# Sample-token convolution in the feed-forward phase: per-sequence windows moved into the `raw`/`conv` rows, with the staging copies on the scalar engine

A Trainium2 kernel in raw Bass, reviewed for correctness before it was run.

## The reference

~~~python
import math
import jax, jax.numpy as jnp
from jax import lax
import numpy as np
D_MODEL = 1024
BATCH = 1
SEQ = 2048
DEPTH = 1
DEC_BATCH = 8
DEC_SEQ = 4
PAST_LEN = 8192
PAGE_SIZE = 128
HEAD_DIM = 64
D_SB = D_MODEL // 2
H_SB = D_SB // HEAD_DIM
CH_MLP = 128
D_MLP = D_MODEL - D_SB
G_MLP = D_MLP // CH_MLP
D_MIX = D_SB + D_MLP
D_IN = 3 * D_SB + 2 * D_MLP
CHUNK = 128
Q_BLOCK = 128
D_FF = 2816
CONV_W = 3
N_MOD = 6
SB_BIAS_INIT = -8.0
EPS = 1e-6
kernel_name = 'hymba_style_stickbreak_gmlp_convffn_step'
def rms_norm(x, g):
    xf = x.astype(jnp.float32)
    y = xf * lax.rsqrt(jnp.mean(xf * xf, axis=-1, keepdims=True) + EPS)
    return (y * g.astype(jnp.float32)).astype(x.dtype)
def _sb_block(q_blk, qpos_blk, k, v, k_pos, sb_bias):
    z = jnp.einsum('bqhd,bkhd->bhqk', q_blk.astype(jnp.float32), k.astype(jnp.float32)) * (HEAD_DIM ** -0.5)
    z = z + sb_bias.astype(jnp.float32)[None, :, None, None]
    mask = k_pos[None, :] < qpos_blk[:, None]
    log1m = jnp.where(mask, jax.nn.log_sigmoid(-z), 0.0)
    suffix = lax.cumsum(log1m, axis=3, reverse=True)
    between = jnp.concatenate([suffix[..., 1:], jnp.zeros_like(suffix[..., :1])], axis=-1)
    a = jnp.where(mask, jnp.exp(jax.nn.log_sigmoid(z) + between), 0.0)
    return jnp.einsum('bhqk,bkhd->bqhd', a, v.astype(jnp.float32)).astype(v.dtype)
def stick_breaking(q, k, v, q_pos, k_pos, sb_bias):
    b, tq, h, dh = q.shape
    qb = min(Q_BLOCK, tq)
    nb = -(-tq // qb)
    pad = nb * qb - tq
    qp = jnp.pad(q, ((0, 0), (0, pad), (0, 0), (0, 0)))
    pp = jnp.pad(q_pos, (0, pad))
    qs = qp.reshape(b, nb, qb, h, dh).transpose(1, 0, 2, 3, 4)
    ps = pp.reshape(nb, qb)
    out = lax.map(lambda a: _sb_block(a[0], a[1], k, v, k_pos, sb_bias), (qs, ps))
    out = out.transpose(1, 0, 2, 3, 4).reshape(b, nb * qb, h, dh)
    return out[:, :tq]
def chunk_spatial_gate(u, vn, w_s, b_s):
    b, t, g, c = u.shape
    nc = -(-t // CHUNK)
    pad = nc * CHUNK - t
    vp = jnp.pad(vn, ((0, 0), (0, pad), (0, 0), (0, 0))).reshape(b, nc, CHUNK, g, c)
    causal = jnp.tril(jnp.ones((CHUNK, CHUNK), dtype=bool))
    w = jnp.where(causal[None], w_s, 0.0)
    mixed = jnp.einsum('gts,bnsgc->bntgc', w, vp) + b_s.T[None, None, :, :, None]
    mixed = mixed.reshape(b, nc * CHUNK, g, c)[:, :t]
    return u * mixed
def decoder_layer(x, c, past_k, past_v, conv_buf, q_pos, k_pos,
                  norm1_g, norm2_g, w_ada, b_ada, w_in, q_norm_g, k_norm_g, sb_bias, v_norm_g,
                  w_s, b_s, w_out, w_up, conv_w, conv_b, w_down):
    bsz, t, _ = x.shape
    mod = (jax.nn.silu(c) @ w_ada + b_ada).reshape(bsz, N_MOD, 1, D_MODEL)
    shift1, scale1, gate1, shift2, scale2, gate2 = [mod[:, i] for i in range(N_MOD)]
    h = rms_norm(x, norm1_g) * (1 + scale1) + shift1
    proj = h @ w_in
    q, k, v, u, vg = jnp.split(proj, [D_SB, 2 * D_SB, 3 * D_SB, 3 * D_SB + D_MLP], axis=-1)
    q = rms_norm(q.reshape(bsz, t, H_SB, HEAD_DIM), q_norm_g)
    k = rms_norm(k.reshape(bsz, t, H_SB, HEAD_DIM), k_norm_g)
    v = v.reshape(bsz, t, H_SB, HEAD_DIM)
    if past_k is None:
        k_all, v_all = k, v
    else:
        k_all = jnp.concatenate([past_k.astype(k.dtype), k], axis=1)
        v_all = jnp.concatenate([past_v.astype(v.dtype), v], axis=1)
    o_sb = stick_breaking(q, k_all, v_all, q_pos, k_pos, sb_bias).reshape(bsz, t, D_SB)
    u = jax.nn.gelu(u).reshape(bsz, t, G_MLP, CH_MLP)
    vn = rms_norm(jax.nn.gelu(vg).reshape(bsz, t, G_MLP, CH_MLP), v_norm_g)
    o_mlp = chunk_spatial_gate(u, vn, w_s, b_s).reshape(bsz, t, D_MLP)
    x = x + gate1 * (jnp.concatenate([o_sb, o_mlp], axis=-1) @ w_out)
    h2 = rms_norm(x, norm2_g) * (1 + scale2) + shift2
    up = h2 @ w_up
    buf = jnp.concatenate([conv_buf.astype(up.dtype), up], axis=1)
    conv = conv_b + sum(conv_w[i] * buf[:, i:i + t] for i in range(CONV_W))
    g_ff, v_ff = jnp.split(conv, 2, axis=-1)
    x = x + gate2 * ((jax.nn.silu(g_ff) * v_ff) @ w_down)
    return x, k, v, vn, buf[:, -(CONV_W - 1):]
def setup_inputs(seed: int = 0) -> dict:
    key = jax.random.key(seed)
    ks = jax.random.split(key, 24)
    n_pages = PAST_LEN // PAGE_SIZE
    n_used = DEC_BATCH * n_pages
    n_pool = n_used + (n_used + 3) // 4
    nrm = jax.random.normal
    f32 = jnp.float32
    return {
        'x_prompt': nrm(ks[0], (BATCH, SEQ, D_MODEL), f32),
        'x_sample': nrm(ks[1], (DEC_BATCH, DEC_SEQ, D_MODEL), f32),
        'c_prompt': nrm(ks[2], (BATCH, D_MODEL), f32),
        'c_sample': nrm(ks[3], (DEC_BATCH, D_MODEL), f32),
        'cache_k': nrm(ks[4], (DEPTH, n_pool, PAGE_SIZE, H_SB, HEAD_DIM), f32),
        'cache_v': nrm(ks[5], (DEPTH, n_pool, PAGE_SIZE, H_SB, HEAD_DIM), f32),
        'state_conv': nrm(ks[6], (DEPTH, DEC_BATCH, CONV_W - 1, 2 * D_FF), f32),
        'page_table': jax.random.permutation(ks[7], n_pool)[:n_used].reshape(DEC_BATCH, n_pages).astype(jnp.int32),
        'norm1_g': 1.0 + 0.02 * nrm(ks[8], (DEPTH, D_MODEL), f32),
        'norm2_g': 1.0 + 0.02 * nrm(ks[9], (DEPTH, D_MODEL), f32),
        'w_ada': 0.5 * D_MODEL ** -0.5 * nrm(ks[10], (DEPTH, D_MODEL, N_MOD * D_MODEL), f32),
        'b_ada': 0.02 * nrm(ks[11], (DEPTH, N_MOD * D_MODEL), f32),
        'w_in': D_MODEL ** -0.5 * nrm(ks[12], (DEPTH, D_MODEL, D_IN), f32),
        'q_norm_g': 1.0 + 0.02 * nrm(ks[13], (DEPTH, HEAD_DIM), f32),
        'k_norm_g': 1.0 + 0.02 * nrm(ks[14], (DEPTH, HEAD_DIM), f32),
        'sb_bias': SB_BIAS_INIT + 0.5 * nrm(ks[23], (DEPTH, H_SB), f32),
        'v_norm_g': 1.0 + 0.02 * nrm(ks[15], (DEPTH, G_MLP, CH_MLP), f32),
        'w_s': CHUNK ** -0.5 * nrm(ks[16], (DEPTH, G_MLP, CHUNK, CHUNK), f32),
        'b_s': 1.0 + 0.1 * nrm(ks[17], (DEPTH, G_MLP, CHUNK), f32),
        'w_out': D_MIX ** -0.5 * nrm(ks[18], (DEPTH, D_MIX, D_MODEL), f32),
        'w_up': D_MODEL ** -0.5 * nrm(ks[19], (DEPTH, D_MODEL, 2 * D_FF), f32),
        'conv_w': CONV_W ** -0.5 * nrm(ks[20], (DEPTH, CONV_W, 2 * D_FF), f32),
        'conv_b': 0.02 * nrm(ks[21], (DEPTH, 2 * D_FF), f32),
        'w_down': D_FF ** -0.5 * nrm(ks[22], (DEPTH, D_FF, D_MODEL), f32),
    }
def reference(x_prompt, x_sample, c_prompt, c_sample, cache_k, cache_v, state_conv, page_table,
              norm1_g, norm2_g, w_ada, b_ada, w_in, q_norm_g, k_norm_g, sb_bias, v_norm_g,
              w_s, b_s, w_out, w_up, conv_w, conv_b, w_down):
    bp, tp, _ = x_prompt.shape
    db, ts, _ = x_sample.shape
    n_pages = page_table.shape[1]
    past_len = n_pages * PAGE_SIZE
    pos_p = jnp.arange(tp, dtype=jnp.int32)
    qpos_s = past_len + jnp.arange(ts, dtype=jnp.int32)
    kpos_s = jnp.arange(past_len + ts, dtype=jnp.int32)
    zero_buf = jnp.zeros((bp, CONV_W - 1, 2 * D_FF), x_prompt.dtype)
    yp, ys = x_prompt, x_sample
    kp_l, vp_l, ks_l, vs_l, gv_l, cp_l, cs_l = [], [], [], [], [], [], []
    for l in range(DEPTH):
        weights = (norm1_g[l], norm2_g[l], w_ada[l], b_ada[l], w_in[l], q_norm_g[l], k_norm_g[l],
                   sb_bias[l], v_norm_g[l], w_s[l], b_s[l], w_out[l], w_up[l], conv_w[l], conv_b[l],
                   w_down[l])
        yp, kp, vp, _, cbp = decoder_layer(yp, c_prompt, None, None, zero_buf, pos_p, pos_p, *weights)
        past_k = cache_k[l][page_table].reshape(db, past_len, H_SB, HEAD_DIM)
        past_v = cache_v[l][page_table].reshape(db, past_len, H_SB, HEAD_DIM)
        ys, ksn, vsn, gvs, cbs = decoder_layer(ys, c_sample, past_k, past_v, state_conv[l],
                                               qpos_s, kpos_s, *weights)
        kp_l.append(kp); vp_l.append(vp); ks_l.append(ksn); vs_l.append(vsn)
        gv_l.append(gvs); cp_l.append(cbp); cs_l.append(cbs)
    k_prompt = jnp.stack(kp_l)
    v_prompt = jnp.stack(vp_l)
    k_sample = jnp.stack(ks_l)
    v_sample = jnp.stack(vs_l)
    gmlp_v_sample = jnp.stack(gv_l)
    conv_prompt = jnp.stack(cp_l)
    conv_sample = jnp.stack(cs_l)
    return (yp, ys, k_prompt, v_prompt, k_sample, v_sample, gmlp_v_sample, conv_prompt, conv_sample)
_drawn_inputs = setup_inputs
def setup_inputs(seed=0):
    import zlib
    import numpy as np
    out = dict(_drawn_inputs(seed))
    spreads = {}
    factors = {'cache_k': 8.0,
     'cache_v': 8.0,
     'norm1_g': 2.974,
     'norm2_g': 8.318,
     'q_norm_g': 8.0,
     'k_norm_g': 7.886,
     'sb_bias': 4.58,
     'v_norm_g': 8.252,
     'b_s': 3.68,
     'conv_b': 8.0}
    for name, (base, spread) in spreads.items():
        noise = np.random.default_rng([zlib.crc32(name.encode()), seed]).standard_normal(out[name].shape)
        drawn = base * np.exp(spread * noise) if base else spread * noise
        out[name] = __import__('jax').numpy.asarray(drawn.astype(out[name].dtype))
    for name, factor in factors.items():
        out[name] = (out[name] * factor).astype(out[name].dtype)
    return out
~~~

## The kernel before

This version passed the check below.

Parts that the change does not touch are left out, as marked.

~~~python
import concourse.bass as bass
from concourse import mybir
from contextlib import ExitStack
F32 = mybir.dt.float32
BF16 = mybir.dt.bfloat16
I32 = mybir.dt.int32
ALU = mybir.AluOpType
ACT = mybir.ActivationFunctionType
AX = mybir.AxisListType
P = 128
D = 1024
KT = D // P
SEQ = 2048
NSEQ, TS = 8, 4
S = NSEQ * TS
H, HD = 8, 64
DSB = H * HD
HP = H // 2
G = 4
DIN = 3 * DSB + 2 * G * P
DFF = 2816
FT = DFF // P
NPAGE = 64
CT = 512
NCH = SEQ // CT
TT = CT // P
EPS = 1e-6
NEG = -1.0e30
QK_SCALE = HD ** -0.5
IN_COLUMNS = {"u": 3 * DSB, "g": 4 * DSB, "q": 0, "k": DSB, "v": 2 * DSB}
def next_inputs(nc, sem, ctx):
    return {"w": ctx.enter_context(nc.sbuf_tensor("in_w", [P, KT, DIN], F32)),
            "hT": ctx.enter_context(nc.sbuf_tensor("in_hT", [P, 2, KT, 2 * P], F32)),
            "hs": ctx.enter_context(nc.sbuf_tensor("in_hs", [P, KT, S], F32)),
            "w_loaded": {kind: sem("in_w_loaded_" + kind) for kind in IN_COLUMNS},
            "sq": ctx.enter_context(nc.sbuf_tensor("in_sq", [P, 2 * DSB], F32)), "rs": ctx.enter_context(nc.sbuf_tensor("in_rs", [P, 2 * P], F32)),
            "cT": ctx.enter_context(nc.sbuf_tensor("in_cT", [P, KT, 32], F32)),
# ... lines 38 to 45 left out
def prepare(nc, sem, a, k, nxt):
    with ExitStack() as ctx:
        def sb(name, shape, dt=F32):
            return ctx.enter_context(nc.sbuf_tensor(name, shape, dt))
# ... lines 50 to 57 left out
        pT = ctx.enter_context(nc.psum_tensor("prep_pT", [P, 2, 512], F32))
        pMod = ctx.enter_context(nc.psum_tensor("prep_pMod", [P, 512], F32))
# ... lines 60 to 65 left out
        pS = ctx.enter_context(nc.psum_tensor("prep_pS", [P, 512], F32))
# ... lines 67 to 205 left out
def constants(nc, ctx):
    def sb(name, shape, dt=F32):
        return ctx.enter_context(nc.sbuf_tensor("k_" + name, shape, dt))
# ... lines 209 to 216 left out
def input_constants(nc, ctx):
    def sb(name, shape, dt=F32):
        return ctx.enter_context(nc.sbuf_tensor("k_" + name, shape, dt))
    return {"wsT": sb("wsT", [P, G, P]), "wd": sb("wd", [S, G, S]), "qg": sb("qg", [P, 1]), "kg": sb("kg", [P, HD]),
            "vg": sb("vg", [P, G, P]), "bs": sb("bs", [P, G]), "bs_s": sb("bs_s", [2 * S, G])}
IN_KINDS = "ugqkv"
NPAIR = SEQ // (2 * P)
LATE = 2 + NSEQ + 4 * TS
SAMPLE = -1
# ... lines 226 to 287 left out
IN_EVENTS = with_conditioning(in_events())
IN_AT = ordinals(IN_EVENTS)
IN_PRODUCTS = [event[1:] for event in IN_EVENTS if event[0] == "mul"]
IN_UNITS = list(dict.fromkeys((p, kind) for p, kind, part in IN_PRODUCTS))
IN_ADDED = [product for product in IN_PRODUCTS if product[2] in (2, 7, 3)]
IN_TAKEN = [product for product in IN_PRODUCTS if product not in IN_ADDED]
# ... lines 294 to 302 left out
IN_EARLIER = last_users(IN_PRODUCTS, lambda product: in_bank(*product))
SAMPLE_ROW = {"g": 0, "u": 32, "q": 64, "v": 96, "k": 0}
TURNS_OF = [event[1:] + (t,) if event[0] == "turn" else (event[1], "mix", t) for event in IN_EVENTS if event[0] in ("turn", "mix")
            for t in range(1 if event[1] == SAMPLE else 2)]
TURN_AT = {turn: n + 1 for n, turn in enumerate(TURNS_OF)}
# ... lines 308 to 310 left out
TURN_EARLIER = last_users(TURNS_OF, turn_bank)
COPIES = [event[1:] + (t,) for event in IN_EVENTS if event[0] == "copy" for t in range(1 if event[1] == SAMPLE else 2)]
COPY_AT = {turn: n + 1 for n, turn in enumerate(COPIES)}
GROUP_ORDER = list(dict.fromkeys(p for p, kind in IN_UNITS))
# ... lines 315 to 317 left out
def project_in(nc, sem, a, k, nxt, dr, out):
    with ExitStack() as ctx:
        def sb(name, shape, dt=F32):
            return ctx.enter_context(nc.sbuf_tensor("in_" + name, shape, dt))
# ... lines 322 to 329 left out
        pB = [ctx.enter_context(nc.psum_tensor(f"in_pB{n}", [P, 512], F32)) for n in range(4)]
        pX = [ctx.enter_context(nc.psum_tensor(f"in_pX{n}", [P, 512], F32)) for n in range(2)]
        pS = ctx.enter_context(nc.psum_tensor("in_pS", [P, 512], F32))
        pM = ctx.enter_context(nc.psum_tensor("in_pM", [P, 512], F32))
# ... lines 334 to 453 left out
        def _(pe):
# ... lines 455 to 504 left out
            for event in IN_EVENTS:
# ... lines 506 to 545 left out
                elif name == "turn":
                    p, use = which
                    R = size(p)
# ... lines 549 to 562 left out
        def _(act):
# ... lines 564 to 613 left out
            for event in IN_EVENTS:
# ... lines 615 to 666 left out
                elif name == "copy":
                    p, use = which
                    R = size(p)
# ... lines 670 to 691 left out
        def _(dve):
# ... lines 693 to 699 left out
            for event in IN_EVENTS:
# ... lines 701 to 712 left out
                elif name == "tdiff":
# ... lines 714 to 717 left out
                    for i, (into, one, two) in enumerate(((T3, B22, B12), (B12, B12, B11), (T2, B22, B12), (T4, B21, T2))):
                        if i:
                            dve.wait_ge(diffs_ready, n + i)
                        dve.tensor_tensor(into, one, two, ALU.subtract).then_inc(diffs_ready, 1)
                elif name == "invert":
                    p = which[0]
# ... lines 724 to 726 left out
                    if p == SAMPLE:
                        dve.wait_ge(inverted, IN_AT[event])
                        dve.tensor_tensor(hs[:], hs[:], rs[:, 0:S].unsqueeze(1).to_broadcast([P, KT, S]), ALU.mult).then_inc(hs_ready, 1)
                        h4 = hs[:].rearrange("p t (b s) -> p t b s", s=TS)
                        for n, (by, op) in enumerate(((k["gain"][:, 0, :, 1:9], ALU.mult), (k["mod"][:, 0:KT, 1:9], ALU.add))):
                            dve.wait_ge(hs_ready, n + 1)
                            dve.tensor_tensor(h4, h4, by.unsqueeze(3).to_broadcast([P, KT, NSEQ, TS]), op).then_inc(hs_ready, 1)
                elif name == "reduce":
                    p, kind = which
# ... lines 736 to 741 left out
                elif name == "hnorm":
# ... lines 743 to 751 left out
                    tile = raw[kind][at, 0:tiles(p), :].rearrange("p n (h e) -> p (n h) e", e=e)
                    dve.tensor_tensor(tile, tile, hrstd[at, 0:n].unsqueeze(2).to_broadcast([R, n, e]), ALU.mult).then_inc(normed, 1)
                elif name == "om":
                    p, R = which[0], size(which[0])
# ... lines 756 to 761 left out
                    for t in range(tiles(p)):
                        dve.wait_ge(turn_done, TURN_AT[p, "mix", t])
                        for g in range(G):
                            at = rows_at(p, "u")
                            u = tile_of(p, "u", t)[:, g * P:g * P + P]
                            ins = dve.scalar_tensor_tensor(u, pX[turn_bank((p, "mix", t))][at, g * P:g * P + P], bs[at, g:g + 1], u, ALU.add, ALU.mult)
                        ins.then_inc(om_ready, 1)
        @block.gpsimd
        def _(pool):
            for event in IN_EVENTS:
                name, *which = event
                if name == "fold":
                    pool.wait_ge(squared, nth("nsq", *which))
                    pool.tensor_tensor(sq[:, 0:4 * P], sq[:, 0:4 * P], sq[:, 4 * P:8 * P], ALU.add).then_inc(folded, 1)
                    pool.wait_ge(folded, 2 * IN_AT[event] - 1)
                    pool.tensor_tensor(sq[:, 0:2 * P], sq[:, 0:2 * P], sq[:, 2 * P:4 * P], ALU.add).then_inc(folded, 1)
                elif name == "scale":
                    p = which[0]
                    pool.wait_ge(inverted, IN_AT["invert", p])
                    for half in range(2):
                        tile = hT[:, p % 2, halfk * half:halfk * half + halfk, :]
                        pool.tensor_tensor(tile, tile, rs[:].unsqueeze(1).to_broadcast([P, halfk, 2 * P]), ALU.mult).then_inc(scaled, 1)
                elif name == "sums":
                    p = which[0]
# ... lines 786 to 788 left out
                    if p:
                        pool.wait_ge(prod_done, prod((p - 1, "k", 3)))
                    pool.tensor_tensor(S1, A21, A22, ALU.add).then_inc(sums_ready, 1)
                    pool.tensor_tensor(S3, A11, A21, ALU.subtract).then_inc(sums_ready, 1)
                    pool.wait_ge(sums_ready, 4 * p + 1)
# ... lines 794 to 796 left out
                elif name == "gain":
                    p, kind = which
                    R = size(p)
# ... lines 800 to 804 left out
                    else:
                        tile = raw["g"][0:R, 0:tiles(p), :]
                        by = k["vg"][0:R].rearrange("p g c -> p (g c)").unsqueeze(1).to_broadcast([R, tiles(p), DSB])
                    pool.tensor_tensor(tile, tile, by, ALU.mult).then_inc(gained, 1)
KC = 512
NQ = SEQ // P
LAG = 3
RS = 6
PAIRS = 2
LEFT_ROWS = 4
# ... lines 815 to 824 left out
def attend_prompt(nc, sem, a, k, dr, out, sa):
    steps = attention_plan()
    NS, NROW = len(steps), PAIRS * NQ
    TURNS = HP // PAIRS
# ... lines 829 to 841 left out
    with ExitStack() as ctx:
        def sb(name, shape, dt=F32):
            return ctx.enter_context(nc.sbuf_tensor("at_" + name, shape, dt))
# ... lines 845 to 851 left out
        pZ = ctx.enter_context(nc.psum_tensor("at_pZ", [P, 2, 2, KC], F32))
        pW = ctx.enter_context(nc.psum_tensor("at_pW", [P, 2, KC], F32))
        pO = ctx.enter_context(nc.psum_tensor("at_pO", [P, 512], F32))
        any_one = ctx.enter_context(nc.psum_tensor("at_one", [P, 512], F32))[:, 0:1]
# ... lines 856 to 940 left out
        def _(act):
            def move(it, t):
                c = KC - (steps[t][4] - steps[t][3])
                act.wait_ge(wT_done, 2 * (NS * it + t) + 2 + 2 * RS)
                act.activation(wT[:, t % 2, 1, c:KC], pW[:, 1, c:KC], ACT.Copy).then_inc(wT_read[1], 1)
            act.sem_inc(stop_ready, 2)
            act.sem_inc(o_copied, 2)
            act.sem_inc(wT_read[1], 1)
            with act.Fori(0, TURNS) as it:
                for s in range(NS + LAG + 1):
                    if s < NS:
# ... lines 952 to 957 left out
                        for into, sign, scale, ready in ((go, 1, -QK_SCALE, go_ready), (stop, 0, QK_SCALE, stop_ready)):
                            for e in range(2):
                                ins = act.activation(into[:, s % RS, e, c:KC], pZ[:, s % 2, e, c:KC], ACT.Sigmoid, scale=scale,
                                                     bias=bias[:, sign, 2 * p + e:2 * p + e + 1])
                                if ready is go_ready or e == 1:
                                    ins.then_inc(ready, 1)
                            if ready is go_ready and s >= LAG:
                                move(it, s - LAG)
                    elif s - LAG < NS:
                        move(it, s - LAG)
                    if 0 <= s - LAG - 1:
                        t = s - LAG - 1
                        p, n, i, lo, hi = steps[t]
                        if lo == 0:
                            act.wait_ge(av_done, NS * it + t + 1)
                            if n % NQ == 0:
                                act.wait_ge(oT_stored[p], 16 * it + 16)
                            act.activation(oT[:, p, i * P:(i + 1) * P], pO[:, 0:P], ACT.Copy).then_inc(o_copied, 1)
        @block.vector
        def _(dve):
# ... lines 978 to 985 left out
            with dve.Fori(0, TURNS) as it:
                dve.wait_ge(stop_ready, NS * it + 2)
                dve.tensor_scalar(bias[:], k["bias"][:, :, bass.ds(2 * PAIRS * it, 2 * PAIRS)], 1.0, None, ALU.mult).then_inc(bias_ready, 1)
                for s in range(NS + LAG):
                    if s >= LAG:
# ... lines 991 to 994 left out
                    if s < NS:
# ... lines 996 to 1000 left out
                        for e in range(2):
# ... lines 1002 to 1004 left out
                            dve.tensor_tensor_scan(left[:, e, x0:x1][:, ::-1], go[:, r, e, c:KC][:, ::-1], other, first,
                                                   ALU.mult, ALU.bypass).then_inc(left_ready, 1)
        @block.gpsimd
        def _(pool):
            with pool.Fori(0, TURNS) as it:
                for s, (p, n, i, lo, hi) in enumerate(steps):
                    c, (x0, x1) = KC - (hi - lo), span(s)
                    pool.wait_ge(stop_ready, NS * it + s + 3)
                    for e in range(2):
                        pool.wait_ge(left_ready, 2 * (NS * it + s) + e + 1)
                        w = stop[:, s % RS, e, c:KC]
                        pool.tensor_tensor(w, w, left[:, e, x0 + 1:x1 + 1], ALU.mult).then_inc(w_ready, 1)
SG = NSEQ // 2
PG = 2
MSTEPS = NPAGE // PG
UNITS = PG * SG
ZC = PG * P
NSTEP = 2 * MSTEPS
SCORE, WEIGH, MOVE, SUM = range(4)
class SampleAttention:
# ... lines 1025 to 1138 left out
    def act_gates(self, act, c0, z):
        act.activation(self.go[:, c0:ZC], z, ACT.Sigmoid, scale=-QK_SCALE, bias=self.k["bias_s"][:, 1:2]).then_inc(self.go_ready, 1)
        act.activation(self.stop[:, c0:ZC], z, ACT.Sigmoid, scale=QK_SCALE, bias=self.k["bias_s"][:, 0:1]).then_inc(self.stop_ready, 1)
    def dve_inputs(self, dve):
        dve.memset(self.zero[:], 0.0).then_inc(self.filled, 1)
# ... lines 1144 to 1147 left out
        for hp in range(HP):
            for e in range(2):
                r, at = slice(HD * e, HD * e + HD), TS * (2 * hp + e)
                ins = dve.tensor_copy(self.q[r, :, hp, at:at + TS], self.qraw[r, hp, :].rearrange("p (b s) -> p b s", s=TS))
        ins.then_inc(self.q_ready, 1)
    def dve_new(self, dve):
        for g in range(2):
# ... lines 1155 to 1158 left out
    def dve_weights(self, dve, Z, g, c0):
# ... lines 1160 to 1162 left out
        dve.tensor_tensor_scan(back(left, c0, ZC), back(self.go, c0, ZC), back(self.go, c0, ZC), left[:, ZC:ZC + 1],
                               ALU.mult, ALU.bypass).then_inc(self.left_ready, 1)
        dve.wait_ge(self.left_ready, Z + 1)
        dve.wait_ge(self.stop_ready, Z + 1)
        dve.tensor_tensor(self.stop[:, c0:ZC], self.stop[:, c0:ZC], left[:, c0 + 1:ZC + 1], ALU.mult).then_inc(self.w_ready, 1)
    def dve_move(self, dve, r, n, g):
        dve.tensor_copy(self.wT[r, 0:n, :].rearrange("p j q -> p (j q)"), self.pZ[g][r, ZC:ZC + n * P]).then_inc(self.wT_read, 1)
# ... lines 1170 to 1182 left out
    def dve_end(self, dve):
        for g in range(2):
            dve.wait_ge(self.sumT_done, g + 1)
            for hp in range(HP):
                for e in range(2):
                    r, at = slice(HD * e, HD * e + HD), TS * (2 * hp + e)
                    src = self.pZ[g][r, hp * P:(hp + 1) * P].rearrange("p (b c) -> p b c", b=SG)[:, :, at:at + TS]
                    ins = dve.tensor_copy(self.o[r, hp, SG * g:SG * g + SG, :], src)
            ins.then_inc(self.o_ready, 1)
RING = 3
HT = 16
CW = CT + S
OUT, UP, DOWN = "out", "up", "down"
HALVES = KT // 2
def unit_order():
    units = [(OUT, p, 0) for p in range(HALVES)]
    after = {f: [(DOWN, f - 10, 0)] for f in range(10, 14)}
    after.update({18: [(DOWN, 0, 1)], 19: [(DOWN, 1, 1)], 21: [(DOWN, 2, 1), (DOWN, 3, 1)] + [(DOWN, p, 2) for p in range(HALVES)]})
    for f in range(FT):
        units += [(UP, f, 0)] + after.get(f, [])
    return units
UNIT = unit_order()
NU = len(UNIT)
AT_UNIT = {unit: j for j, unit in enumerate(UNIT)}
PLAIN = {j: n for n, j in enumerate(j for j, unit in enumerate(UNIT) if unit[0] != UP)}
# ... lines 1208 to 1227 left out
PRODUCTS = product_order()
NPROD = len(PRODUCTS)
PROD_AT = {jp: n + 1 for n, jp in enumerate(PRODUCTS)}
TAKEN = [(j, p) for j, p in PRODUCTS if UNIT[j][0] == UP and p in (1, 4, 6, 5)]
ADDED = [jp for jp in PRODUCTS if jp not in TAKEN]
TAKE_AT = {jp: n + 1 for n, jp in enumerate(TAKEN)}
ADD_AT = {jp: n + 1 for n, jp in enumerate(ADDED)}
DIFFS = [(UP, 0), (DOWN, 0), (DOWN, 1), (DOWN, 2), (OUT, 0)]
DIFF_AT = {key: 4 * n for n, key in enumerate(DIFFS)}
FOLDS = 2 * (HALVES - 1) - 1
SLOT_UNITS = [sum(1 for j in range(NU) if j % RING == r) for r in range(RING)]
# ... lines 1239 to 1285 left out
STEPS = [range(0, 23), range(23, 45), range(45, NSTEP), ()]
PLANS = [chunk_plan(c, STEPS[c]) for c in range(NCH)]
def finish_layer(nc, sem, a, k, dr, out, sa):
    with ExitStack() as ctx:
        sb = lambda name, shape, dt=F32: ctx.enter_context(nc.sbuf_tensor("ff_" + name, shape, dt))
        w = sb("w", [P, RING, 2 * D])
        act_in = sb("act_in", [P, KT, CW])
        diff = {kind: sb("diff_" + kind, [P, 3, HALVES, CW // 2]) for kind in (UP, DOWN)}
        sums = sb("sums", [P, 2, 3, D // 2])
        x = sb("x", [P, KT, CW])
        hidden = sb("hidden", [P, HT, CW])
        rs = sb("rs", [P, CW])
        raw = sb("raw", [P, 2, 2, CW + 2])
        conv = sb("conv", [P, 2, 2, CW])
        halo = sb("halo", [P, 2, 2 * FT])
        spare = sa.kpage[:].rearrange("p j s d -> p (j s d)")
        halo_s = spare[:, 0:2 * NSEQ * 2 * FT].rearrange("p (f b r) -> p f b r", f=2 * FT, b=NSEQ)
        at = 2 * NSEQ * 2 * FT
        ring_s = spare[:, at:at + 2 * 2 * 6 * NSEQ].rearrange("p (n h b s) -> p n h b s", n=2, h=2, b=NSEQ)
        at += 2 * 2 * 6 * NSEQ
        part_s = spare[:, at:at + 2 * 2 * S].rearrange("p (n h q) -> p n h q", n=2, h=2)
        pB = [ctx.enter_context(nc.psum_tensor(f"ff_pB{n}", [P, 512], F32)) for n in range(4)]
        in_loaded, ins_loaded = sem("ff_in_loaded"), sem("ff_in_sample_loaded")
        x_loaded, y_stored = [sem(f"ff_x_loaded{p}") for p in range(HALVES)], [sem(f"ff_y_stored{p}") for p in range(HALVES)]
        w_loaded = [sem(f"ff_w_loaded{r}") for r in range(RING)]
        prod_done, taken, added = sem("ff_product_done"), sem("ff_product_taken"), sem("ff_product_added")
        squared, summed, rooted, inverted = sem("ff_squared"), sem("ff_summed"), sem("ff_rooted"), sem("ff_inverted")
        scaled_dve, scaled_pool, h_ready, hs_ready = sem("ff_scaled_dve"), sem("ff_scaled_pool"), sem("ff_h_ready"), sem("ff_h_sample_ready")
        sums_ready, diffs_ready = sem("ff_sums_ready"), sem("ff_diffs_ready")
        halo_zero, halo_in, halo_out, convolved = sem("ff_halo_zero"), sem("ff_halo_in"), sem("ff_halo_out"), sem("ff_convolved")
        tapped, sig_done, silu_ready, hid_ready = (sem("ff_" + n) for n in ("tapped", "sig_done", "silu_ready", "hid_ready"))
        squared_dve, folded, gated_s = sem("ff_squared_dve"), sem("ff_folded"), sem("ff_gated_sample")
        near_in, halo_s_out = sem("ff_near_in"), sem("ff_halo_sample_out")
        st_loaded, st_stored, part_ready = sem("ff_st_loaded"), sem("ff_st_stored"), sem("ff_part_ready")
        def width(c):
            return CW if c == NCH - 1 else CT
        def prod(c, j, p):
            return NPROD * c + PROD_AT[j, p]
        def ups(c, f):
            return FT * c + f
        def diffs_made(c, kind, g, n):
            if kind == OUT:
                c -= 1
            return 4 + 4 * len(DIFFS) * c + DIFF_AT[kind, g] + n
        def drained(eng, c, j, p):
            if (j, p) in TAKE_AT:
# ... lines 1332 to 1340 left out
        def moving_of(c, kind, g):
            W, H = width(c), width(c) // 2
# ... lines 1343 to 1355 left out
        def prompt_half(c, half):
            H = width(c) // 2
# ... lines 1358 to 1364 left out
        def _(sp):
            cat = dr["catT"].rearrange("(r p) q -> p r q", p=P)
            sp.dma_start(act_in[:, :, 0:CT], cat[:, :, 0:CT]).then_inc(in_loaded, 16)
            for c in range(NCH - 1):
                for N in STEPS[c]:
# ... lines 1370 to 1372 left out
            sa.sp_store(sp)
            sp.dma_start(act_in[:, :, CT:CW], cat[:, :, SEQ:SEQ + S]).then_inc(ins_loaded, 16)
            sp.dma_start(halo_s.rearrange("p f b r -> p (f b r)"), a["state_cols"]).then_inc(st_loaded, 16)
            sp.wait_ge(halo_out, 2 * FT * NCH)
            sp.dma_start(out["conv_p_cols"], halo[:].rearrange("p r f -> p (r f)")).then_inc(st_stored, 16)
            sp.wait_ge(halo_s_out, 2 * FT)
            sp.dma_start(out["conv_s_cols"], halo_s.rearrange("p f b r -> p (f b r)")).then_inc(st_stored, 16)
            sp.wait_ge(st_stored, 32)
        @block.tensor
        def _(pe):
            def multiply(c, j, p):
                kind, q, g = UNIT[j]
                H = width(c) // 2
                A11, A12, S1, A22, S2, S3, S4 = weights_of(j)
                B11, T1, B21, B22, T2, T3, T4 = moving_of(c, kind, g)
                A, C = pB[2 * (j % 2)][:, 0:H], pB[2 * (j % 2) + 1][:, 0:H]
                head = (kind, g) if kind == DOWN else (kind, 0)
                opens = (q == 0)
                if p == 1:
# ... lines 1392 to 1400 left out
                    if opens and kind == DOWN:
                        pe.wait_ge(hid_ready, ups(c, KT * g + depth(j)))
                if p == 2:
                    if j >= 2:
# ... lines 1405 to 1409 left out
                    if opens and kind == DOWN:
                        pe.wait_ge(hid_ready, ups(c, KT * g + 2 * depth(j)))
                if p == 6:
                    if opens:
# ... lines 1414 to 1435 left out
            def sum_squares(c, half, d):
                H = width(c) // 2
# ... lines 1438 to 1468 left out
        def _(act):
            x_cols = a["x_cols"].rearrange("(r p) q -> p r q", p=P)
            y_cols = out["y_cols"].rearrange("(r p) q -> p r q", p=P)
            def load_in(c):
                act.wait_ge(prod_done, prod(c - 1, AT_UNIT[UP, FT - 1, 0], 4))
                src = dr["catT"].rearrange("(r p) q -> p r q", p=P)[:, :, CT * c:CT * c + CT]
                act.dma_start(act_in[:, :, 0:CT], src).then_inc(in_loaded, 16)
            def load_x(c, q):
                if c:
                    act.wait_ge(y_stored[q], 16 * c)
                act.dma_start(x[:, q:KT:HALVES, 0:width(c)], x_cols[:, q:KT:HALVES, columns(c)]).then_inc(x_loaded[q], 16)
            def store_y(c, j, q):
                drained(act, c, j, 4)
                act.dma_start(y_cols[:, q:KT:HALVES, columns(c)], x[:, q:KT:HALVES, 0:width(c)]).then_inc(y_stored[q], 16)
            def square(c, q):
                drained(act, c, q, 4)
                act.activation(hidden[:, q, 0:width(c)], x[:, q, 0:width(c)], ACT.Square)
                act.activation(hidden[:, HALVES + q, 0:width(c)], x[:, HALVES + q, 0:width(c)], ACT.Square).then_inc(squared, 1)
            def root(c, half):
                H = width(c) // 2
# ... lines 1489 to 1493 left out
                    n = HALVES * (2 * c + half) + kt // 2 + 1
                    if kt % 2:
                        act.wait_ge(scaled_pool, n)
                    else:
                        act.wait_ge(scaled_dve, n)
                    act.activation(act_in[:, kt, cols], act_in[:, kt, cols], ACT.Identity, scale=k["gain"][:, 1, kt, 0:1],
                                   bias=k["mod"][:, 24 + kt, 0:1]).then_inc(h_ready, 1)
            def last_tap(c, f, half):
                ft = half * FT + f
                act.activation(conv[:, f % 2, half, 0:width(c)], raw[:, f % 2, half, 2:2 + width(c)], ACT.Identity,
                               scale=k["vecT"][:, 196 + ft:197 + ft], bias=k["vecT"][:, 64 + ft:65 + ft]).then_inc(convolved, 1)
                at = 2 * ups(c, f) + half + 1
                if at <= 2 * FT:
                    act.wait_ge(halo_zero, 1)
                else:
                    act.wait_ge(halo_out, at - 2 * FT)
                act.activation(raw[:, f % 2, half, 0:2], halo[:, :, ft], ACT.Copy).then_inc(halo_in, 1)
                act.wait_ge(halo_in, at)
                act.activation(halo[:, :, ft], raw[:, f % 2, half, CT:CT + 2], ACT.Copy).then_inc(halo_out, 1)
            def gate(c, f):
                act.wait_ge(tapped, 4 * ups(c, f) + 2)
                act.activation(raw[:, f % 2, 0, 0:width(c)], conv[:, f % 2, 0, 0:width(c)], ACT.Sigmoid).then_inc(sig_done, 1)
            def collect(c, j, p):
                kind, f, g = UNIT[j]
                W, H = width(c), width(c) // 2
                A, C = pB[2 * (j % 2)][:, 0:H], pB[2 * (j % 2) + 1][:, 0:H]
                gr, vr = raw[:, f % 2, 0, 2:2 + W], raw[:, f % 2, 1, 2:2 + W]
                earlier = UNIT[j - 1][1] if j and UNIT[j - 1][0] == UP else None
                if p == 1 and earlier is not None and j != HALVES + 1:
                    drained(act, c, j - 1, 3)
                    last_tap(c, earlier, 0)
                if kind == UP and p in (1, 6, 5, 4):
                    act.wait_ge(prod_done, prod(c, j, p))
                    if p == 1 and ups(c, f) >= 2:
                        act.wait_ge(hid_ready, ups(c, f) - 1)
                    dst = {1: gr[:, 0:H], 6: gr[:, H:W], 5: vr[:, H:W], 4: vr[:, 0:H]}[p]
                    act.activation(dst, C if p == 5 else A, ACT.Copy).then_inc(taken, 1)
                if p == 4 and kind == UP:
                    if j == HALVES:
# ... lines 1533 to 1573 left out
            for q in range(HALVES):
                act.wait_ge(y_stored[q], 16 * NCH)
        @block.vector
        def _(dve):
            def difference(c, key, i):
# ... lines 1579 to 1582 left out
                if i == 0:
# ... lines 1584 to 1591 left out
                    else:
                        dve.wait_ge(hid_ready, ups(c, min(KT * g + KT, FT)))
                else:
                    dve.wait_ge(diffs_ready, diffs_made(c, kind, g, i if i < 3 else 2))
# ... lines 1596 to 1606 left out
                into, one, two = ((B12, B12, B11), (T2, B22, B12), (T3, T2, B11), (T4, B21, T2))[i]
                dve.tensor_tensor(into, one, two, ALU.subtract).then_inc(diffs_ready, 1)
            def add_gated(c, j, p):
                kind, q, g = UNIT[j]
                W, H = width(c), width(c) // 2
                A, C = pB[2 * (j % 2)], pB[2 * (j % 2) + 1]
# ... lines 1613 to 1627 left out
                if W > CT and p == (3 if j == HALVES - 1 else 4):
                    gate_sample(j, 16 if kind == OUT else 40)
                dve.scalar_tensor_tensor(x[:, d, lo:hi], bank[:, 0:hi - lo], mod, x[:, d, lo:hi], ALU.mult, ALU.add).then_inc(added, 1)
            def add_sample(j, p, bank, half):
                into = part_s[:, j % 2, int(half), :]
                if p in (6, 5):
                    dve.tensor_copy(into, bank).then_inc(part_ready, 1)
                else:
                    dve.wait_ge(part_ready, 5 * PLAIN[j] + 2)
                    dve.tensor_tensor(into, into, bank, ALU.add).then_inc(part_ready, 1)
            def gate_sample(j, first):
                q = UNIT[j][1]
                part = part_s[:, j % 2, :, :].rearrange("p h (b s) -> p h b s", s=TS)
                by = k["mod"][:, first + q:first + KT:HALVES, 1:9].unsqueeze(3).to_broadcast([P, 2, NSEQ, TS])
                dve.wait_ge(part_ready, 5 * PLAIN[j] + 4)
                dve.tensor_tensor(part, part, by, ALU.mult).then_inc(part_ready, 1)
                dve.wait_ge(part_ready, 5 * PLAIN[j] + 5)
                into = x[:, q:KT:HALVES, CT:CW]
                dve.tensor_tensor(into, into, part_s[:, j % 2, :, :], ALU.add).then_inc(gated_s, 1)
            def square_last(c, p):
                H, q = width(c) // 2, HALVES - 1
                parts = {2: ((q, 0),), 4: ((KT - 1, 0),), 3: ((q, 1), (KT - 1, 1))}.get(p, ())
                for d, half in parts:
# ... lines 1651 to 1653 left out
                    cols = slice(half * H, half * H + H)
                    dve.tensor_tensor(hidden[:, d, cols], x[:, d, cols], x[:, d, cols], ALU.mult).then_inc(squared_dve, 1)
            def combine(c, j, p):
                kind, f, g = UNIT[j]
                W, H = width(c), width(c) // 2
                A, C = pB[2 * (j % 2)][:, 0:H], pB[2 * (j % 2) + 1][:, 0:H]
# ... lines 1660 to 1667 left out
                elif p in (2, 7, 3):
                    dve.wait_ge(prod_done, prod(c, j, p))
                    drained(dve, c, j, {2: 1, 7: 5, 3: 6}[p])
                    dst = {2: gr[:, 0:H], 7: vr[:, H:W], 3: gr[:, H:W]}[p]
                    dve.tensor_tensor(dst, dst, A if p == 7 else C, ALU.add).then_inc(added, 1)
                if p == tap_at(j, 1) and earlier is not None:
                    first_taps(c, earlier, 1)
            def first_taps(c, f, half):
                ft = half * FT + f
                at = 2 * ups(c, f) + half + 1
                sample = c == NCH - 1
                r_s = raw[:, f % 2, half, 2 + CT:2 + CW].rearrange("p (b s) -> p b s", s=TS) if sample else None
                cv_s = conv[:, f % 2, half, CT:CW].rearrange("p (b s) -> p b s", s=TS) if sample else None
                near = ring_s[:, f % 2, half, :, :]
                dve.wait_ge(convolved, at)
                if sample:
                    dve.tensor_copy(near[:, :, 0:2], halo_s[:, ft, :, :])
                    dve.tensor_copy(near[:, :, 2:6], r_s).then_inc(near_in, 1)
                    dve.wait_ge(near_in, 2 * f + half + 1)
                    dve.tensor_copy(halo_s[:, ft, :, :], r_s[:, :, 2:4]).then_inc(halo_s_out, 1)
                dve.wait_ge(halo_in, at)
                for i in (1, 0):
                    tap = k["vecT"][:, 108 + FT * 2 * i + ft:109 + FT * 2 * i + ft]
                    if i == 0:
                        dve.wait_ge(tapped, 4 * ups(c, f) + 2 * half + 1)
                    cv = conv[:, f % 2, half, 0:CT]
                    ins = dve.scalar_tensor_tensor(cv, raw[:, f % 2, half, i:i + CT], tap, cv, ALU.mult, ALU.add)
                    if sample:
                        ins = dve.scalar_tensor_tensor(cv_s, near[:, :, i:i + TS], tap, cv_s, ALU.mult, ALU.add)
                    ins.then_inc(tapped, 1)
            def invert(c, half):
                H = width(c) // 2
                cols = slice(half * H, half * H + H)
                dve.wait_ge(rooted, 2 * c + half + 1)
                dve.reciprocal(rs[:, cols], rs[:, cols]).then_inc(inverted, 1)
            def scale(c, half):
                invert(c, half)
                dve.wait_ge(inverted, 2 * c + half + 1)
                cols = prompt_half(c, half)
                for kt in range(0, KT, 2):
                    dve.tensor_tensor(act_in[:, kt, cols], x[:, kt, cols], rs[:, cols], ALU.mult).then_inc(scaled_dve, 1)
                if half and c == NCH - 1:
                    h_s = act_in[:, :, CT:CW]
                    h4 = h_s.rearrange("p t (b s) -> p t b s", s=TS)
                    dve.tensor_tensor(h_s, x[:, :, CT:CW], rs[:, CT:CW].unsqueeze(1).to_broadcast([P, KT, S]), ALU.mult).then_inc(hs_ready, 1)
                    for n, (by, op) in enumerate(((k["gain"][:, 1, :, 1:9], ALU.mult), (k["mod"][:, 24:32, 1:9], ALU.add))):
                        dve.wait_ge(hs_ready, n + 1)
                        dve.tensor_tensor(h4, h4, by.unsqueeze(3).to_broadcast([P, KT, NSEQ, TS]), op).then_inc(hs_ready, 1)
            sa.dve_new(dve)
            dve.memset(halo[:], 0.0).then_inc(halo_zero, 1)
            for i in range(4):
                difference(-1, (OUT, 0), i)
            for c in range(NCH):
                if c == NCH - 1:
                    dve.wait_ge(st_loaded, 16)
                for kind, *which in PLANS[c]:
                    if kind == "mul":
                        combine(c, *which)
                    elif kind == "diff":
                        difference(c, *which)
                    elif kind == "scale":
                        scale(c, *which)
                    elif kind == "sa":
                        sa.dve_piece(dve, *which)
# ... lines 1732 to 1736 left out
        def _(pool):
            def weight_sums(c, j):
# ... lines 1739 to 1745 left out
                pool.tensor_tensor(S3, A11, A21, ALU.subtract).then_inc(sums_ready, 1)
                pool.tensor_tensor(A21, A21, A22, ALU.add).then_inc(sums_ready, 1)
                pool.wait_ge(sums_ready, at + 2)
                pool.tensor_tensor(S2, A21, A11, ALU.subtract).then_inc(sums_ready, 1)
                pool.wait_ge(sums_ready, at + 3)
                pool.tensor_tensor(S4, A12, S2, ALU.subtract).then_inc(sums_ready, 1)
            def gated(c, f):
                pool.wait_ge(sig_done, ups(c, f) + 1)
                pool.wait_ge(tapped, 4 * ups(c, f) + 4)
                sg = raw[:, f % 2, 0, 0:width(c)]
                pool.tensor_tensor(sg, sg, conv[:, f % 2, 0, 0:width(c)], ALU.mult).then_inc(silu_ready, 1)
                pool.wait_ge(silu_ready, ups(c, f) + 1)
                pool.tensor_tensor(hidden[:, f % HT, 0:width(c)], sg, conv[:, f % 2, 1, 0:width(c)], ALU.mult).then_inc(hid_ready, 1)
            def scale(c):
                for half in range(2):
                    cols = prompt_half(c, half)
                    pool.wait_ge(inverted, 2 * c + half + 1)
                    for kt in range(1, KT, 2):
                        pool.tensor_tensor(act_in[:, kt, cols], x[:, kt, cols], rs[:, cols], ALU.mult).then_inc(scaled_pool, 1)
            def fold(c, q):
                W = width(c)
                pool.wait_ge(squared, HALVES * c - c + q + 1)
                for n, d in enumerate((q, HALVES + q)):
                    if d:
                        at = FOLDS * c + 2 * q + n - 1
                        if at > FOLDS * c:
                            pool.wait_ge(folded, at)
                        pool.tensor_tensor(hidden[:, 0, 0:W], hidden[:, 0, 0:W], hidden[:, d, 0:W], ALU.add).then_inc(folded, 1)
            weight_sums(0, 0)
            for c in range(NCH):
# ... lines 1776 to 1786 left out
OUTPUTS = {
# ... lines 1788 to 1791 left out
SCRATCH = {"qT": (DSB, SEQ + S), "kT": (DSB, SEQ + S), "catT": (D, SEQ + S)}
def decoder_step(nc, a, dr, out):
    with ExitStack() as ctx:
        def sem(name):
            return ctx.enter_context(nc.semaphore(name))
# ... lines 1797 to 1802 left out
        sb = lambda name, shape, dt=F32: ctx.enter_context(nc.sbuf_tensor(name, shape, dt))
        sa = SampleAttention(nc, sem, sb, a, k, dr, out)
        attend_prompt(nc, sem, a, k, dr, out, sa)
        sa.place_rest(sb, lambda name: ctx.enter_context(nc.psum_tensor(name, [P, 512], F32)))
# ... lines 1807 to 1832 left out
def kernel(**inputs):
# ... lines 1834 to 1838 left out
    for name, value in lay_in(np, inputs).items():
        value = np.ascontiguousarray(value)
        arrays["in_" + name] = value
        a[name] = nc.dram_tensor("in_" + name, value.shape, mybir.dt.from_np(value.dtype), kind="ExternalInput").ap()
    out = {n: nc.dram_tensor("out_" + n, s, F32, kind="ExternalOutput").ap() for n, s in OUTPUTS.items()}
    dr = {n: nc.dram_tensor("scratch_" + n, s, F32).ap() for n, s in SCRATCH.items()}
# ... lines 1845 to 1848 left out
~~~

## The change

In the last chunk the eight sample sequences need a three-tap convolution over two carried columns plus four new ones. The change appends a 48-column block of eight six-column windows to each `raw` row, so one instruction per tap, one bias/last-tap activation and one sigmoid cover prompt and sample columns together. The staging copies and the carried-state update move from the vector engine to the scalar engine, just before the last tap. The pool engine then picks the four valid columns of each window into `hidden`. This removes the separate sample taps and the `ring_s` buffer.

~~~diff
--- before.py
+++ after.py
@@ -1193,8 +1193,9 @@
 HT = 16
 CW = CT + S
 OUT, UP, DOWN = "out", "up", "down"
 HALVES = KT // 2
+NEAR = NSEQ * (TS + 2)
 def unit_order():
     units = [(OUT, p, 0) for p in range(HALVES)]
     after = {f: [(DOWN, f - 10, 0)] for f in range(10, 14)}
     after.update({18: [(DOWN, 0, 1)], 19: [(DOWN, 1, 1)], 21: [(DOWN, 2, 1), (DOWN, 3, 1)] + [(DOWN, p, 2) for p in range(HALVES)]})
@@ -1294,16 +1295,14 @@
         sums = sb("sums", [P, 2, 3, D // 2])
         x = sb("x", [P, KT, CW])
         hidden = sb("hidden", [P, HT, CW])
         rs = sb("rs", [P, CW])
-        raw = sb("raw", [P, 2, 2, CW + 2])
-        conv = sb("conv", [P, 2, 2, CW])
+        raw = sb("raw", [P, 2, 2, 2 + CW + NEAR])
+        conv = sb("conv", [P, 2, 2, 2 + CW + NEAR])
         halo = sb("halo", [P, 2, 2 * FT])
         spare = sa.kpage[:].rearrange("p j s d -> p (j s d)")
         halo_s = spare[:, 0:2 * NSEQ * 2 * FT].rearrange("p (f b r) -> p f b r", f=2 * FT, b=NSEQ)
         at = 2 * NSEQ * 2 * FT
-        ring_s = spare[:, at:at + 2 * 2 * 6 * NSEQ].rearrange("p (n h b s) -> p n h b s", n=2, h=2, b=NSEQ)
-        at += 2 * 2 * 6 * NSEQ
         part_s = spare[:, at:at + 2 * 2 * S].rearrange("p (n h q) -> p n h q", n=2, h=2)
         pB = [ctx.enter_context(nc.psum_tensor(f"ff_pB{n}", [P, 512], F32)) for n in range(4)]
         in_loaded, ins_loaded = sem("ff_in_loaded"), sem("ff_in_sample_loaded")
         x_loaded, y_stored = [sem(f"ff_x_loaded{p}") for p in range(HALVES)], [sem(f"ff_y_stored{p}") for p in range(HALVES)]
@@ -1318,8 +1317,10 @@
         near_in, halo_s_out = sem("ff_near_in"), sem("ff_halo_sample_out")
         st_loaded, st_stored, part_ready = sem("ff_st_loaded"), sem("ff_st_stored"), sem("ff_part_ready")
         def width(c):
             return CW if c == NCH - 1 else CT
+        def taps_width(c):
+            return CW + NEAR if c == NCH - 1 else CT
         def prod(c, j, p):
             return NPROD * c + PROD_AT[j, p]
         def ups(c, f):
             return FT * c + f
@@ -1499,9 +1500,18 @@
                     act.activation(act_in[:, kt, cols], act_in[:, kt, cols], ACT.Identity, scale=k["gain"][:, 1, kt, 0:1],
                                    bias=k["mod"][:, 24 + kt, 0:1]).then_inc(h_ready, 1)
             def last_tap(c, f, half):
                 ft = half * FT + f
-                act.activation(conv[:, f % 2, half, 0:width(c)], raw[:, f % 2, half, 2:2 + width(c)], ACT.Identity,
+                if c == NCH - 1:
+                    sample = raw[:, f % 2, half, 2 + CT:2 + CW].rearrange("p (b s) -> p b s", s=TS)
+                    near = raw[:, f % 2, half, 2 + CW:2 + CW + NEAR].rearrange("p (b s) -> p b s", s=TS + 2)
+                    if (f, half) == (0, 0):
+                        act.wait_ge(st_loaded, 16)
+                    act.activation(near[:, :, 0:2], halo_s[:, ft, :, :], ACT.Copy)
+                    act.activation(near[:, :, 2:2 + TS], sample, ACT.Copy).then_inc(near_in, 1)
+                    act.wait_ge(near_in, 2 * f + half + 1)
+                    act.activation(halo_s[:, ft, :, :], sample[:, :, TS - 2:TS], ACT.Copy).then_inc(halo_s_out, 1)
+                act.activation(conv[:, f % 2, half, 0:taps_width(c)], raw[:, f % 2, half, 2:2 + taps_width(c)], ACT.Identity,
                                scale=k["vecT"][:, 196 + ft:197 + ft], bias=k["vecT"][:, 64 + ft:65 + ft]).then_inc(convolved, 1)
                 at = 2 * ups(c, f) + half + 1
                 if at <= 2 * FT:
                     act.wait_ge(halo_zero, 1)
@@ -1511,9 +1521,9 @@
                 act.wait_ge(halo_in, at)
                 act.activation(halo[:, :, ft], raw[:, f % 2, half, CT:CT + 2], ACT.Copy).then_inc(halo_out, 1)
             def gate(c, f):
                 act.wait_ge(tapped, 4 * ups(c, f) + 2)
-                act.activation(raw[:, f % 2, 0, 0:width(c)], conv[:, f % 2, 0, 0:width(c)], ACT.Sigmoid).then_inc(sig_done, 1)
+                act.activation(raw[:, f % 2, 0, 0:taps_width(c)], conv[:, f % 2, 0, 0:taps_width(c)], ACT.Sigmoid).then_inc(sig_done, 1)
             def collect(c, j, p):
                 kind, f, g = UNIT[j]
                 W, H = width(c), width(c) // 2
                 A, C = pB[2 * (j % 2)][:, 0:H], pB[2 * (j % 2) + 1][:, 0:H]
@@ -1674,28 +1684,16 @@
                     first_taps(c, earlier, 1)
             def first_taps(c, f, half):
                 ft = half * FT + f
                 at = 2 * ups(c, f) + half + 1
-                sample = c == NCH - 1
-                r_s = raw[:, f % 2, half, 2 + CT:2 + CW].rearrange("p (b s) -> p b s", s=TS) if sample else None
-                cv_s = conv[:, f % 2, half, CT:CW].rearrange("p (b s) -> p b s", s=TS) if sample else None
-                near = ring_s[:, f % 2, half, :, :]
                 dve.wait_ge(convolved, at)
-                if sample:
-                    dve.tensor_copy(near[:, :, 0:2], halo_s[:, ft, :, :])
-                    dve.tensor_copy(near[:, :, 2:6], r_s).then_inc(near_in, 1)
-                    dve.wait_ge(near_in, 2 * f + half + 1)
-                    dve.tensor_copy(halo_s[:, ft, :, :], r_s[:, :, 2:4]).then_inc(halo_s_out, 1)
                 dve.wait_ge(halo_in, at)
                 for i in (1, 0):
                     tap = k["vecT"][:, 108 + FT * 2 * i + ft:109 + FT * 2 * i + ft]
                     if i == 0:
                         dve.wait_ge(tapped, 4 * ups(c, f) + 2 * half + 1)
-                    cv = conv[:, f % 2, half, 0:CT]
-                    ins = dve.scalar_tensor_tensor(cv, raw[:, f % 2, half, i:i + CT], tap, cv, ALU.mult, ALU.add)
-                    if sample:
-                        ins = dve.scalar_tensor_tensor(cv_s, near[:, :, i:i + TS], tap, cv_s, ALU.mult, ALU.add)
-                    ins.then_inc(tapped, 1)
+                    cv = conv[:, f % 2, half, 0:taps_width(c)]
+                    dve.scalar_tensor_tensor(cv, raw[:, f % 2, half, i:i + taps_width(c)], tap, cv, ALU.mult, ALU.add).then_inc(tapped, 1)
             def invert(c, half):
                 H = width(c) // 2
                 cols = slice(half * H, half * H + H)
                 dve.wait_ge(rooted, 2 * c + half + 1)
@@ -1717,10 +1715,8 @@
             dve.memset(halo[:], 0.0).then_inc(halo_zero, 1)
             for i in range(4):
                 difference(-1, (OUT, 0), i)
             for c in range(NCH):
-                if c == NCH - 1:
-                    dve.wait_ge(st_loaded, 16)
                 for kind, *which in PLANS[c]:
                     if kind == "mul":
                         combine(c, *which)
                     elif kind == "diff":
@@ -1751,12 +1747,16 @@
                 pool.tensor_tensor(S4, A12, S2, ALU.subtract).then_inc(sums_ready, 1)
             def gated(c, f):
                 pool.wait_ge(sig_done, ups(c, f) + 1)
                 pool.wait_ge(tapped, 4 * ups(c, f) + 4)
-                sg = raw[:, f % 2, 0, 0:width(c)]
-                pool.tensor_tensor(sg, sg, conv[:, f % 2, 0, 0:width(c)], ALU.mult).then_inc(silu_ready, 1)
+                sg = raw[:, f % 2, 0, 0:taps_width(c)]
+                pool.tensor_tensor(sg, sg, conv[:, f % 2, 0, 0:taps_width(c)], ALU.mult).then_inc(silu_ready, 1)
                 pool.wait_ge(silu_ready, ups(c, f) + 1)
-                pool.tensor_tensor(hidden[:, f % HT, 0:width(c)], sg, conv[:, f % 2, 1, 0:width(c)], ALU.mult).then_inc(hid_ready, 1)
+                if c == NCH - 1:
+                    near = lambda t: t[:, 2 + CW:2 + CW + NEAR].rearrange("p (b s) -> p b s", s=TS + 2)[:, :, 0:TS]
+                    into = hidden[:, f % HT, CT:CW].rearrange("p (b s) -> p b s", s=TS)
+                    pool.tensor_tensor(into, near(raw[:, f % 2, 0, :]), near(conv[:, f % 2, 1, :]), ALU.mult)
+                pool.tensor_tensor(hidden[:, f % HT, 0:CT], sg[:, 0:CT], conv[:, f % 2, 1, 0:CT], ALU.mult).then_inc(hid_ready, 1)
             def scale(c):
                 for half in range(2):
                     cols = prompt_half(c, half)
                     pool.wait_ge(inverted, 2 * c + half + 1)
~~~

## The check

The check is the build for the chip, then a run in the instruction-level simulator with its race detector on. The run must end, and the outputs must be finite and agree with the reference within bounds. The ways it can end:

A. it passes
B. a data race: two accesses to the same memory (SBUF, PSUM or DRAM) that nothing orders, a PSUM bank conflict among them
C. a semaphore race: a wait that different increments can meet, or an increment or clear that is not ordered with a wait and can change what the wait sees
D. deadlock or hang: instructions wait on each other for ever, whether the build finds the cycle, the simulator stops, or the run times out
E. NaN or inf turns up in an output or on the way
F. wrong values: finite, but they differ from the reference by more than the check allows
G. a read of memory that was never written or still holds another tile's data, or an access out of bounds
H. the build refuses the kernel: no space, an operand or instruction that the hardware rules do not allow, or a check of the builder such as low-precision accumulation
I. the chip stops the program with an error

## The review, before the run

**Index arithmetic.** CT=512, CW=544, NEAR=48, so a row has 594 columns.
- `raw` holds halo at 0:2, prompt at 2:514, sample at 514:546 and windows at 546:594.
- Output column j uses raw j, j+1 and j+2. With `taps_width`=592 the highest read is 593, the last column.
- Sample (b,s) needs window elements s, s+1 and s+2, so its result is at 546+6b+s. `near(...)[:, :, 0:TS]` picks exactly that, up to 546+42+3=591, which is written.
- Conv columns 592:594 are never written and never read.
- Prompt outputs 0..511 read raw only up to 513, so no sample column leaks in.

**Uninitialised reads.** The two copies fill columns 0:2 and 2:6 of all eight windows before the wide activation. Outputs 512:546 and the last two of each window but the last are finite, and `hidden` takes none of them.

**Window RAW on the scalar engine.** The first copy has no increment. The second increments `near_in`, and `act.wait_ge(near_in, 2 * f + half + 1)` follows. In-order completion covers the first copy, as `square` already relies on. The same wait orders the old-state read before the `halo_s` overwrite. `near_in` now has one incrementing engine, once per (f, half), in the order already used by `convolved`.

**Vector engine reading windows.** It waits for `convolved`, which is incremented after the copies. `tapped` still rises by two per half, so 4*ups+2 and 4*ups+4 remain right.

**Sigmoid over `raw`.** `gate` now overwrites 0:592, windows included. Its wait for 4*ups+2 means both half-0 taps have finished. Those taps waited for `convolved` and `halo_in`, which come after the copy that reads `sample`.

**Reuse after two units.** Taking product 1 waits for `hid_ready` ≥ ups-1, which is gating of f-2. The new pool multiply into `hidden[..., CT:CW]` has no increment, but the prompt multiply behind it has one. The pool cores each work in order, so its completion implies the earlier one. Both multiplies follow the `silu_ready` wait, and their outputs are disjoint.

**Sample raw columns.** These are complete when `last_tap` runs. The old activation already read through CW there, after the drained waits.

**State load.** The scalar engine waits for `st_loaded` at the first (f, half), which covers all later reads of `halo_s`. The SP load does not depend on chunk-3 work, so no cycle forms. `halo_s_out` reaches 44 = 2*FT, as SP expects.

**Removed vector wait on `st_loaded`.** This also stood before writes to `part_s`, which lives in `kpage` and moves to 704:832. `halo_s` takes 0:704, so the load does not overlap it. The remaining question is the last page loads and reads. `STEPS[3]` is empty, and plain products need attention output stored by `sa.sp_store` and reloaded under `ins_loaded`. `add_sample` works on chunk-3 products behind `prod_done`, so page use is already ordered before it.

**Operands.** The three-dimensional views have matching shapes, partition starts agree, and the pool touches only SBUF. `sg[:, 0:CT]` and the sample write together cover `hidden`'s 544 columns.

**Numerics.** The sample taps are added in the same order as before, and the saved state is still s=2,3.

**Space.** This is the place that deserves the least trust. `raw` grows by 4\*48\*4 = 768 bytes and `conv` by 4\*50\*4 = 800 bytes, so 1568 bytes per partition. The visible `ff_` buffers total about 150.5 KiB. The Trainium skill's SBUF page gives about 208 KiB usable. Roughly 57 KiB remains for constants and sample attention, whose allocations are mostly not shown. Placing small buffers inside `kpage` hints that room is short, though it does not prove that 1.5 KiB is missing.

Chances: A 77%, B 5%, C 1%, D 2%, E 1%, F 3%, G 2%, H 8%, I 1%.

Forecast: A

## The result

The version passed the check. It also gave the right result on a Trainium2 chip.

## Which parts matter

Each of these was run through the same check:

- the change without its part at lines 1721 to 1758 (from `if c == NCH - 1:`) of the kernel before: gave wrong values ("output 0 (1, 2048, 1024): relative error 3.708e-06 (under 2e-2 is asked for); farthest at (0, 988, 827): -130.75750732421875 for -130.7588653564453 / output 1 (8, 4, 1024): relative error 7.367e-01 (under 2e-2 is asked for); farthest at (2, 1, 451): -105.28956604003906 for 15.373717308044434 / output 2 (1, 1, 2048, 8, 64): relative error 7.669e-07 (under 2e-2 is asked for); farthest at (0, 0, 1893, 4, 43): -20.314483642578125 for -20.31462860107422")

## Why

The version passes, with the race detector on, and gave the right result on a Trainium2 chip.

**The window layout.** CT is 512, CW is 544 and NEAR is 48, so a `raw` row has 594 columns: halo 0:2, prompt 2:514, sample 514:546, windows 546:594. The taps read `raw[:, f % 2, half, i:i + taps_width(c)]` with a width of 592. The last-tap activation starts at column 2 and ends at 593, the row's last column. The two `near` copies fill all six columns of each of the eight windows first.

**Picking the results.** Token (b, s) has its result at 546+6b+s. `near` slices from `2 + CW` and keeps `[:, :, 0:TS]`, which lands on those columns in both `raw` and `conv`, because the sigmoid writes each column at the index it reads. The two columns after a window's four results straddle sequences, or for the last window are not computed, and they are dropped.

The run with a part left out decides this place. It kept the old `gated`, which takes the sample results from columns 512:544. There, column 512+4b+s convolves raw columns 512+4b+s to 514+4b+s. For s of 2 or 3 those are the right tokens. For s of 0 or 1 they include one or two tokens from the end of the previous sequence, or of the prompt for b=0, in place of the carried state. The run reports output 1 at "relative error 7.367e-01", farthest at (2, 1, 451), which has s=1. Output 0 stays at 3.708e-06, as it should with prompt columns untouched. That run also kept the vector engine's wait on `st_loaded`; an extra wait does not explain wrong numbers.

**Staging on one engine.** `act.wait_ge(near_in, 2 * f + half + 1)` stands between the window copies and both later uses: the overwrite of `halo_s` and the wide activation. Only the second copy increments `near_in`; in-order completion covers the first. Dropping the wait would leave a same-engine read after write unordered (not run).

**Handover to the vector engine.** It waits for `convolved`, raised after the staging, and for `halo_in`. `tapped` still rises by two per half, so `gate` at 4*ups+2 and `gated` at 4*ups+4 keep their meaning. The wider sigmoid overwrites the half-0 windows only after both half-0 taps.

**The pool's first multiply.** The sample product carries no increment, and the prompt product after it carries `hid_ready`. Both follow the `silu_ready` wait and write disjoint columns of `hidden`. Had the increment sat on the first of the two, a reader could pass `hid_ready` before the second had written (not run).

**Reuse.** Unit f's first taken product waits for `hid_ready` of at least ups-1, the gating of f-2. This protects the wider rows as it did the narrower ones.

**Carried state.** The wait on `st_loaded` moved with the reads and writes of `halo_s`. `halo_s_out` rises once per (f, half), 44 times, which is the 2*FT that the store waits for.

**Not settled.** `part_s` moved to columns 704:832 of the old page buffer, and the vector wait that also stood before its writes is gone. The pass shows no race there, but the waits that tie chunk-3 products to the end of page use are partly in lines left out. The total SBUF use is not visible either; the build accepted 1568 more bytes per partition.

## On a chip

The simulator pass leaves open whether the pool's sample multiply, which has no increment, is always complete when the next multiply raises `hid_ready`. The Trainium skill's GPSIMD page says each core serves its own 16 partitions and completion needs all eight cores, which supports that order, since both multiplies use the same partitions. The chip result was right, but nothing shown says how many runs it covers.

## The review in hindsight

The forecast was right. The step that decided it was the index arithmetic, "Sample (b,s) needs window elements s, s+1 and s+2, so its result is at 546+6b+s", joined to the check that `near` picks exactly those columns. The run with the old `gated` kept confirms that the sample output is wrong without this selection.

The weakest step was the one on `part_s`: "so page use is already ordered before it". It rests on product waits in lines left out, so the printed code supports it but does not prove it. The concern about space was computed correctly at 1568 bytes and left as a chance; the printed parts could not close it, and the build did.

## What to carry to other kernels

When separate small sequences are folded into one long operation, write the column formula for each element and check that every later consumer selects the same columns. In this kernel a consumer left on the old slice gave finite but wrong numbers, and by the column formula the tokens that go wrong are the first two of each sequence. When staging moves to another engine, move its waits along with it and recount each semaphore. Then ask what else the removed wait stood in front of.
